# A change to a kernel

A Trainium2 kernel in Tile. Each change is traced through the code before it is run; then its result is given, and at the end why.

## The inputs

From the reference program:

~~~python
D_MODEL = 1024
BATCH = 1
SEQ = 256
DEPTH = 2
GRID_W = 64
CTX_LEN = 256
HEAD_DIM = 64
ROPE_BASE = 10000.0
EPS = 1e-6
NEG_INF = -1e30
Q_BLOCK = 128
MLA_HEADS = 8
MLA_NOPE = 64
MLA_ROPE = 32
MLA_V = 64
MLA_Q_RANK = 256
MLA_KV_RANK = 128
MLA_IN = MLA_Q_RANK + MLA_KV_RANK + MLA_ROPE
NA_HEADS = 8
NA_KR_MAX = 8
NA_KC = 16
NA_CB = 16
NA_KB = 2 * NA_KC
SWA_HEADS = 16
SWA_KV_HEADS = 2
SWA_WINDOW = 128
SWA_BLOCK = 128
D_FF = (-(-8 * D_MODEL // 3) + 255) // 256 * 256
EVEN_IN = MLA_IN + 3 * NA_HEADS * HEAD_DIM
EVEN_OUT = MLA_HEADS * MLA_V + NA_HEADS * HEAD_DIM
ODD_IN = (SWA_HEADS + 2 * SWA_KV_HEADS) * HEAD_DIM
ODD_OUT = SWA_HEADS * HEAD_DIM
N_EVEN = (DEPTH + 1) // 2
N_ODD = DEPTH // 2
GROUP_WIDTH = D_MODEL // 4
N_GROUPS = 5
MIX_WIDTH = N_GROUPS * GROUP_WIDTH
POOL_WINDOWS = (2, 4, 8, 16)
POOL_CH = GROUP_WIDTH // len(POOL_WINDOWS)
CONV_WIDTH = 31
SHORT_CONV_WIDTH = 3
DIFF_HEADS = 4
DIFF_HEAD_DIM = GROUP_WIDTH // (2 * DIFF_HEADS)
MEM_HEADS = 4
def setup_inputs(seed=0):
    out = dict(first_inputs(seed))
    for name, value in second_inputs(seed + 1).items():
        if name != "x":
            out[name + "_2"] = value
    return out
def setup_inputs(seed=0):
    import zlib
    import numpy as np
    out = dict(_drawn_inputs(seed))
    spreads = {}
    factors = {'mla_q_norm': 8.0,
     'mla_kv_norm': 8.0,
     'na_rel_bias': 8.0,
     'swa_sinks': 8.0,
     'conv_ln_g_2': 5.105,
     'conv_ln_b_2': 5.705,
     'diff_qk_norm_2': 6.627,
     'diff_subln_2': 6.081,
     'mem_norm_2': 4.293,
     'mem_qk_norm_2': 3.991,
     'group_norm_2': 2.784,
     'norm_ffn_2': 7.885}
    for name, (base, spread) in spreads.items():
        noise = np.random.default_rng([zlib.crc32(name.encode()), seed]).standard_normal(out[name].shape)
        drawn = base * np.exp(spread * noise) if base else spread * noise
        out[name] = jnp.asarray(drawn.astype(out[name].dtype))
    for name, factor in factors.items():
        out[name] = (out[name] * factor).astype(out[name].dtype)
    return out
~~~

## The kernel

This version passes the check below. Parts that the changes do not touch are left out, as marked.

~~~python
import math
from contextlib import ExitStack
import numpy as np
import concourse.bacc as _bacc
import concourse.bass as bass
import concourse.tile as tile
from concourse import mybir
from concourse.bass_utils import run_bass_kernel_spmd
FT = mybir.dt.float32
FR = mybir.dt.float32r
F16 = mybir.dt.float16
BF = mybir.dt.bfloat16
# ... lines 13 to 15 left out
OP = mybir.AluOpType
AX = mybir.AxisListType
# ... lines 18 to 22 left out
WCH = 1024
# ... lines 24 to 28 left out
NSLOT = 88
# ... lines 30 to 54 left out
NA = 64
GCH = (0, 64, 128)
# ... lines 57 to 63 left out
class Builder:
# ... lines 65 to 69 left out
    def pool(self, name, bufs=1, **kw):
        return self.tc.tile_pool(name=name, bufs=bufs, **kw)
    def stream(self, src, w=WCH, lo_on=None):
        nc = self.nc
        raw = self.wp.tile([128, WCH], FT, name="raw", bufs=3)
# ... lines 75 to 84 left out
    def bank(self, tag, dt=FT):
        return self.pp.tile([128, 512], dt, name=tag, tag=tag, bufs=self.psb[tag])
    def mm3(self, out, wh, wl, xh, xl, start, stop):
        mm = self.nc.tensor.matmul
        mm(out, wh, xh, start=start, stop=False)
        mm(out, wh, xl, start=False, stop=False)
        mm(out, wl, xh, start=False, stop=stop)
# ... lines 92 to 126 left out
    def rs1(self, sets, T=256, pre=True):
        nc, V, sp = self.nc, self.nc.vector, self.sp
        nt = T // 128
        n = sum(m.shape[-1] for _, m in sets)
        cs = self.bank("C")
# ... lines 132 to 154 left out
        with self.tc.high_priority(offset=self.hpo):
            V.tensor_scalar(v[:, :N], cs[:, :N], EPS, None, op0=OP.add)
            self.newton(y[:, :N], v[:, :N], t_[:, :N])
        return yf, offs, n, nt
    def tiny(self):
        return (self.sp.tile([128, 32], FT, name="rs_v", bufs=2), self.sp.tile([128, 32], I32, name="rs_y", bufs=6),
                self.sp.tile([128, 32], FT, name="rs_t", bufs=2))
    def newton(self, y, v, t_):
        V = self.nc.vector
        yf = y.bitcast(FT)
        V.tensor_scalar(y, v.bitcast(I32), 1, None, op0=OP.logical_shift_right)
        V.tensor_scalar(y, y, -1, 0x5F3759DF, op0=OP.mult, op1=OP.add)
        V.tensor_scalar(v, v, -0.5, None, op0=OP.mult)
        for _ in range(3):
            V.tensor_tensor(out=t_, in0=yf, in1=yf, op=OP.mult)
            V.tensor_tensor(out=t_, in0=t_, in1=v, op=OP.mult)
            V.scalar_tensor_tensor(yf, t_, 1.5, yf, op0=OP.add, op1=OP.mult)
    def sums_final(self, X, g1):
        nc, V, sp = self.nc, self.nc.vector, self.sp
        cs = self.bank("C")
        acc = [None, None]
        for k in range(8):
            for j in range(2):
                sq = sp.tile([128, 256], FT, name="sq", bufs=3)
                nc.scalar.activation(sq, X[:, k], AF.Square, scale=g1[:, k:k + 1] if j else 1.0)
                if acc[j] is not None:
                    V.tensor_tensor(out=acc[j], in0=sq, in1=acc[j], op=OP.add)
                else:
                    acc[j] = sp.tile([128, 256], FT, name="fm", bufs=2)
                    V.tensor_copy(acc[j], sq)
        for j in range(2):
            for t in range(2):
                nc.tensor.matmul(cs[:, 2 * j + t:2 * j + t + 1], acc[j][:, t * 128:t * 128 + 128], self.c1024,
# ... lines 188 to 190 left out
        with self.tc.high_priority(offset=self.hpo):
            V.tensor_scalar(v[:, 0:2], cs[:, 0:2], EPS, None, op0=OP.add)
            V.scalar_tensor_tensor(v[:, 2:4], v[:, 0:2], EPS, cs[:, 2:4], op0=OP.mult, op1=OP.add)
            self.newton(y[:, 0:4], v[:, 0:4], t_[:, 0:4])
        return yf, [(2, 1), (0, 1)], 1, 2
    def scaled(self, dst, ps, r):
        if r is None:
            self.nc.scalar.copy(dst, ps)
        else:
            self.nc.vector.tensor_tensor(out=dst, in0=ps, in1=r, op=OP.mult)
    def norm_lin(self, X, gain, src, n, u, xh, xl, evac, final=None):
        nc, V = self.nc, self.nc.vector
        uh, ul = u
        for k in range(8):
            nc.scalar.activation(uh[:, k], X[:, k], AF.Copy, scale=gain[:, k:k + 1])
            V.scalar_tensor_tensor(ul[:, k], X[:, k], gain[:, k:k + 1], uh[:, k].bitcast(FT),
                                   op0=OP.mult, op1=OP.subtract)
        box = []
        def h1():
            box.append(self.sums(X) if final is None else self.sums_final(X, final))
        def h2():
            box[:] = self.rs2(box[0])
            r = self.sp.tile([128, 256], FT, name="rr", bufs=1)
            nc.scalar.copy(r, box[0])
            box.append(r)
            for k in range(8):
                t = self.sp.tile([128, self.SW], FT, name="nt", bufs=3)[:, :256]
                V.scalar_tensor_tensor(t, X[:, k], gain[:, k:k + 1], box[0], op0=OP.mult, op1=OP.mult)
# ... lines 219 to 221 left out
        self.lin(src, n, uh, ul, slice(0, 256), 256, ev, lead=NLD, hooks={NL[0]: h1, NL[1]: h2})
        if final is not None:
            for k in range(8):
                V.scalar_tensor_tensor(X[:, k], X[:, k], final[:, k:k + 1], box[1], op0=OP.mult, op1=OP.mult)
    def rs2(self, st):
        nc, V, sp = self.nc, self.nc.vector, self.sp
# ... lines 228 to 230 left out
        bank, used = None, 512
        R = {}
        for j, (o, g) in enumerate(offs):
            if used + T > 512:
                bank, used = self.bank("B"), 0
            if g > 1 and j % 2 == 0:
                w = sum(x[1] for x in offs[j:j + 2])
                for t in range(nt):
                    R[t] = sp.tile([128, self.SW], FT, name="nt", bufs=3)[:, :128 * w // g]
                    (V.tensor_copy if RC[t] == "v" else nc.scalar.copy)(
                        R[t].rearrange("p (g k) -> p g k", g=w),
                        yf[:, t * n + o:t * n + o + w, None].to_broadcast([128, w, 128 // g]))
            for t in range(nt):
                c = t * n + o
                if g == 1:
                    st = yf[:, c:c + 1].to_broadcast([128, 128])
                else:
                    st = R[t][:, (j % 2) * 128:(j % 2) * 128 + 128]
                nc.tensor.matmul(bank[:, used + t * 128:used + t * 128 + 128], st, self.ident, start=True, stop=True)
            res.append(bank[:, used:used + T])
            used += T
        return res
    def split(self, hi, lo, src, he="s", le="v"):
        nc = self.nc
        if he == "s":
            nc.scalar.copy(hi, src)
# ... lines 257 to 260 left out
    def sums(self, X):
        return self.rs1([([X[:, k] for k in range(8)], self.c1024)])
    def norm_mod(self, H, l, b0, xh, xl, vs=None, st=None):
        nc, M = self.nc, self.M
        for v in vs or range(len(H)):
            X = H[v]
            r, = self.rs2(self.sums(X) if st is None else st)
            st = None
            s = slice(v * 256, v * 256 + 256)
            for k in range(8):
                t = self.sp.tile([128, self.SW], FT, name="nt", bufs=3)[:, :256]
                nc.vector.scalar_tensor_tensor(t, X[:, k], M[:, l, b0 + 8 + k, v:v + 1], r, op0=OP.mult, op1=OP.mult)
                nc.scalar.activation(xh[:, k, s], t, AF.Identity, bias=M[:, l, b0 + k, v:v + 1], scale=1.0)
                nc.vector.scalar_tensor_tensor(xl[:, k, s], t, M[:, l, b0 + k, v:v + 1],
                                               xh[:, k, s].bitcast(FT), op0=OP.add, op1=OP.subtract)
    def norm_gain(self, X, gain, xh, xl, T=256, keep=None):
        nc = self.nc
        X = X if isinstance(X, list) else [X[:, k] for k in range(8)]
        r, = self.rstd([(X, self.c1024)], T)
        for k in range(8):
            if keep is None:
                t = self.sp.tile([128, self.SW], FT, name="nt", bufs=3)[:, :T]
            else:
                t = keep[:, k, :T]
            nc.vector.scalar_tensor_tensor(t, X[k], gain[:, k:k + 1], r, op0=OP.mult, op1=OP.mult)
            if xh is not None:
                self.split(xh[:, k, :T], xl[:, k, :T], t, le="g" if k % 2 else "v")
    def run(self):
        nc = self.nc
        with ExitStack() as ctx:
            self.ctx = ctx
            ctx.enter_context(self.tc.nc.allow_low_precision("f32r parts of exact splits"))
            self.cp = ctx.enter_context(self.pool("consts"))
            self.wp = ctx.enter_context(self.pool("weights"))
            self.psb = {"A": 4, "B": 2, "C": 2}
# ... lines 296 to 299 left out
            X = self.cp.tile([128, 8, 256], FT, name="X")
            with self.pool("small1") as self.sp:
                self.SW = 512
                self.first(X)
            if self.stop in ("att0", "mid0", "l0", "mid1"):
                return
            with self.pool("small2") as self.sp:
                self.SW = 256
                self.iotaf = self.sp.tile([128, 128], FT, name="iotaf")
                nc.gpsimd.iota(self.iotaf, pattern=[[1, 128]], base=0, channel_multiplier=0,
                               allow_small_or_imprecise_dtypes=True)
                self.iota16 = self.sp.tile([128, 128], F16, name="iota16")
                nc.vector.tensor_copy(self.iota16, self.iotaf)
                for l in range(DEPTH):
                    self.mixer(l, X)
                    if self.stop in (f"cat{l}", f"xm{l}"):
                        return
                    self.peer(l, X)
                    if self.stop == f"x{l + 1}":
                        break
    def setup(self):
# ... lines 321 to 327 left out
        self.ident, self.ones256 = self.mats[:, 0:128], self.mats[:, 128:256]
# ... lines 329 to 334 left out
    def mods_setup(self, hp):
        nc = self.nc
        self.cb = hp.tile([128, 2, 1024], FT, name="cb")
        self.cs = self.cp.tile([128, 8, 2], FT, name="cs")
        nc.scalar.activation(self.cs, self.c, AF.Silu)
    def mods(self, l, n, hooks=()):
        nc = self.nc
        ps = self.bank("B")
        for c in range(4):
            raw = self.wp.tile([128, WCH], FT, name="raw", bufs=3)
            nc.sync.dma_start(raw, self.i["modw"][l, n, c])
            for kk in range(2):
                k = 2 * c + kk
                nc.tensor.matmul(ps[0:2], self.cs[:, k], raw[:, kk * 512:kk * 512 + 512], start=k == 0, stop=k == 7)
            if (n, c) in hooks:
                hooks[n, c]()
        row = self.rowp.tile([2, 512], FT, name="row", bufs=2)
        nc.scalar.copy(row, ps[0:2])
        p2 = self.bank("C")
        for b in range(4):
            nc.tensor.matmul(p2[:, 2 * b:2 * b + 2], row[:, b * 128:b * 128 + 128], self.ident[0:2, 0:2],
                             start=True, stop=True)
        nc.vector.tensor_tensor(out=self.M[:, l, 4 * n:4 * n + 4, :],
                                in0=p2[:, :8].rearrange("p (a b) -> p a b", b=2),
                                in1=self.MB[:, l, 4 * n:4 * n + 4, None].to_broadcast([128, 4, 2]), op=OP.add)
    def mod_cols(self, l, b, vs=(0, 1)):
        nc = self.nc
        if self.mp is None:
            raw = self.wp.tile([128, WCH], FT, name="raw", bufs=3)
        else:
            raw = self.mp.tile([128, WCH], FT, name="mraw", bufs=2)
        self.tc.keep_in_program_order(nc.sync.dma_start(raw, self.i["modt"][l, b]))
        for v in vs:
            if self.mp is None:
                j = self.jp.tile([128, WCH], BF, name="junk", bufs=1)
            else:
                j = self.sp.tile([128, WCH], BF, name="junk", tag="nt", bufs=3)
            nc.vector.scalar_tensor_tensor(j, raw, 1.0, self.cb[:, v], op0=OP.mult, op1=OP.mult,
                                           accum_out=self.M[:, l, b, v:v + 1])
        if b % 8 == 7:
            s, v1 = slice(b - 7, b + 1), vs[-1] + 1
            nc.vector.tensor_tensor(out=self.M[:, l, s, :v1], in0=self.M[:, l, s, :v1],
                                    in1=self.MB[:, l, s, None].to_broadcast([128, 8, v1]), op=OP.add)
    def more_mods(self, n):
        for _ in range(n):
            if self.todo:
                self.mod_cols(*self.todo.pop(0))
    def attend(self, S, nk, scale, V, o, sink=None):
        nc, sp, ap = self.nc, self.sp, self.atp
        st = sp.tile([128, 10], FT, name="st", bufs=4)
        w = nk * 128
        for q in range(2):
            nc.vector.reduce_max(st[:, q:q + 1], S[q], axis=AX.X)
        if sink is not None:
            nc.vector.tensor_scalar(st[:, 0:2], st[:, 0:2], scale, sink, op0=OP.mult, op1=OP.max)
            nc.vector.tensor_scalar(st[:, 2:4], st[:, 0:2], -1.0, None, op0=OP.mult)
        else:
            nc.vector.tensor_scalar(st[:, 2:4], st[:, 0:2], -scale, None, op0=OP.mult)
        e = ap.tile([128, 2, 512], FT, name="e", bufs=2)
        for q in range(2):
            nc.scalar.activation(e[:, q, :w], S[q], AF.Exp, bias=st[:, 2 + q:3 + q], scale=scale,
                                 accum_out=st[:, 4 + q:5 + q])
        if sink is not None:
            nc.scalar.activation(st[:, 8:10], st[:, 2:4], AF.Exp, bias=sink, scale=1.0)
            nc.vector.tensor_tensor(out=st[:, 4:6], in0=st[:, 4:6], in1=st[:, 8:10], op=OP.add)
        nc.vector.reciprocal(st[:, 6:8], st[:, 4:6])
        for q in range(2):
            nc.vector.tensor_scalar(e[:, q, :w], e[:, q, :w], st[:, 6 + q:7 + q], None, op0=OP.mult)
        pts = ap.tile([128, 4, 256], FT, name="pts", bufs=2)
        for kp in range(nk // 2):
            pt = self.bank("C")
            for kk in range(2):
                for q in range(2):
                    nc.tensor.transpose(pt[:, kk * 256 + q * 128:kk * 256 + q * 128 + 128],
                                        e[:, q, (2 * kp + kk) * 128:(2 * kp + kk) * 128 + 128], self.ident)
            dst = pts[:, 2 * kp:2 * kp + 2].rearrange("p a b -> p (a b)")
# ... lines 411 to 416 stand in the diff
        hl = fp.tile([128, NFB, T], FR, name="hl")
        gate = {}
        def evac(n, ps):
            if n % 2 == 0:
                s = self.sp.tile([128, self.SW], FT, name="nt", bufs=3)
                nc.scalar.activation(s[:, :T], ps[:, :T], AF.Silu)
                gate[0] = s
            else:
                f = n // 2
                h = self.sp.tile([128, self.SW], FT, name="nt", bufs=3)
                nc.vector.tensor_tensor(out=h[:, :T], in0=gate[0][:, :T], in1=ps[:, :T], op=OP.mult)
                self.split(hh[:, f], hl[:, f], h[:, :T], he="v")
        return hh, hl, evac
    def swiglu_down(self, l, H, T, hh, hl, mid=None):
        nc, i, M = self.nc, self.i, self.M
        for n in range(8):
            ps = self.bank("A")
            W = []
            for c in range(3):
                k0 = c * 8
                k1 = min(k0 + 8, NFB)
                W.append(self.stream(i["w_down"][l, n, :, k0 * 128:k1 * 128], (k1 - k0) * 128))
            w = 256 if n == 7 else T
            for v in range(T // w):
                c = slice(v * w, v * w + w)
                for k in range(NFB):
                    hi, lo = W[k // 8]
                    s = slice((k % 8) * 128, (k % 8) * 128 + 128)
                    self.mm3(ps[:, c], hi[:, s], lo[:, s], hh[:, k, c], hl[:, k, c], k == 0, k == NFB - 1)
                    if v == 1 and k == MIDK and mid is not None:
                        mid()
                for u in ((v,) if n == 7 else range(T // 256)):
                    s = slice(u * 256, u * 256 + 256)
                    nc.vector.scalar_tensor_tensor(H[u][:, n], ps[:, s], M[:, l, 40 + n, u:u + 1], H[u][:, n],
                                                   op0=OP.mult, op1=OP.add)
# ... lines 452 to 457 left out
    def first(self, X):
        nc, i, tc = self.nc, self.i, self.tc
        with ExitStack() as ctx:
            hp = ctx.enter_context(self.pool("hres"))
            C = hp.tile([128, 8, 256], FT, name="HC")
            H = [X, C]
            self.mods_setup(hp)
            self.todo = [(0, b) for b in range(16, 40)]
            with self.pool("mraws") as self.mp:
                self.att0(H, hp)
            self.mp = None
            if self.stop in ("att0", "mid0"):
                return
            with self.pool("ffn0") as fp:
# ... lines 472 to 475 left out
                hh, hl, evac = self.swiglu(512, fp)
                self.todo = [(0, b) for b in range(40, 48)] + [(1, b) if b < 16 else (1, b, (0,)) for b in range(48)]
                def mid():
                    self.st = self.sums(X)
# ... lines 480 to 484 left out
                self.swiglu_down(0, H, 512, hh, hl, mid)
# ... lines 486 to 490 left out
            self.mv = kv.tile([128, 2, 256], FT, name="mv")
            self.memctx = ExitStack()
            mp = self.memctx.enter_context(self.pool("mem0", side="right"))
            self.mt = [mp.tile([128, 4, 256], FT, name=f"mt{j}") for j in range(2)]
            self.mh = mp.tile([128, 8, 256], FR, name="mh")
            self.ml = mp.tile([128, 8, 256], FR, name="ml")
            self.kt = mp.tile([128, 2, 256], FT, name="kt")
            self.att1(H, hp)
            if self.stop == "mid1":
                self.dump(X)
                return
            with self.pool("ffn1") as fp:
                xh = fp.tile([128, 8, 256], FR, name="xh")
                xl = fp.tile([128, 8, 256], FR, name="xl")
                self.norm_mod([X], 1, 24, xh, xl, st=self.st)
                hh, hl, evac = self.swiglu(256, fp)
                self.lin(i["w_gu"][1], 2 * NFB, xh, xl, slice(0, 256), 256, evac, lead=3)
                self.mem_kn(0, self.kt)
                self.swiglu_down(1, [X], 256, hh, hl)
    def start(self, H, xr, xh, xl):
        nc, i, M = self.nc, self.i, self.M
        V = nc.vector
        src = (i["x0"], i["c0"])
        with self.pool("rowp") as self.rowp:
            for b in (8, 32):
                V.tensor_scalar(self.MB[:, :, b:b + 8], self.MB[:, :, b:b + 8], 1.0, None, op0=OP.add)
# ... lines 517 to 529 left out
        for k in range(8):
            for v in range(2):
                c = slice(v * 256, v * 256 + 256)
                sc, sh = M[:, 0, 8 + k, v:v + 1], M[:, 0, k, v:v + 1]
                nc.scalar.activation(xh[:, k, c], xr[:, k, c], AF.Identity, bias=sh, scale=sc)
                V.tensor_scalar(xr[:, k, c], xr[:, k, c], sc, sh, op0=OP.mult, op1=OP.add)
                e = V if (2 * k + v) % 3 else nc.gpsimd
                e.tensor_tensor(out=xl[:, k, c], in0=xr[:, k, c], in1=xh[:, k, c].bitcast(FT), op=OP.subtract)
        self.lo_pat = "gv"
    def att0(self, H, hp):
        nc, i, tc = self.nc, self.i, self.tc
        with self.pool("att0") as ap:
            self.atp = ap
            xh = ap.tile([128, 8, 512], FR, name="xh")
# ... lines 544 to 551 stand in the diff
            full = slice(0, 512)
            with self.pool("mla_in") as ip:
                rc = ip.tile([128, 2, 256], FT, name="rc")
                self.tc.keep_in_program_order(nc.sync.dma_start(rc, i["rope0"]))
                pq = nv[:, 0:3]
                qh = ip.tile([128, 3, 512], FR, name="qh")
                ql = ip.tile([128, 3, 512], FR, name="ql")
                def ev_q(n, ps):
                    nc.scalar.copy(pq[:, n], ps)
                self.lin(i["w_mla"], 3, xh, xl, full, 512, ev_q, lead=3)
                krt = nv[:, 3]
                def ev_r(n, ps):
                    nc.scalar.copy(krt[64:96], ps[64:96])
# ... lines 565 to 568 left out
                def rot(v):
# ... lines 570 to 573 left out
                    nc.vector.tensor_tensor(out=v, in0=t, in1=u, op=OP.add)
# ... lines 575 to 583 left out
                def norm2(v):
                    c = slice(v * 256, v * 256 + 256)
                    rr = self.rs2(st[v])
                    for b in range(3):
                        t = self.sp.tile([128, self.SW], FT, name="nt", bufs=3)[:, :256]
                        nc.vector.scalar_tensor_tensor(t, pq[:, b, c], self.col("q_norm", 3)[:, b:b + 1], rr[b // 2],
                                                       op0=OP.mult, op1=OP.mult)
                        self.split(qh[:, b, c], ql[:, b, c], t)
                def rope_k():
                    rot(krt[64:96, None, 0:256])
                    for h in range(8):
                        nc.gpsimd.tensor_copy(mk[64:96, h], krt[64:96])
                def naqk(j):
                    def ev_n(n, ps):
                        n += 2 * j
                        d = nq[:, n] if n < 4 else nk[:, n - 4]
                        nc.scalar.copy(d, ps)
                        self.more_mods(MQ)
                    self.lin(i["w_naqk"][2 * j:2 * j + 2], 2, xh, xl, full, 512, ev_n)
                def q_up(c):
                    hi, lo = self.stream(i["w_qup"][c], 768)
                    for hh in range(4):
                        h = 4 * c + hh
                        ps = self.bank("A")
# ... lines 608 to 614 stand in the diff
                        ps = self.bank("A")
                        s = slice(h * 64, h * 64 + 64)
                        self.mm3(ps[:64], hi[:, s], lo[:, s], qh[:, 2], ql[:, 2], True, True)
                        nc.scalar.copy(mk[:64, h], ps[:64])
                def uv():
                    hi, lo = st["kv"]
                    for t in range(4):
                        ps = self.bank("A")
                        s = slice(t * 128, t * 128 + 128)
                        self.mm3(ps, qh[:, 2, s], ql[:, 2, s], hi[:, 512:], lo[:, 512:], True, True)
                        nc.scalar.copy(mv[:, t], ps)
                def rope_q():
                    with self.tc.high_priority(offset=self.hpo):
                        for h in range(8):
                            rot(mq[64:96, h:h + 1, 0:256])
                def nav():
                    pv = [self.bank("A") for _ in range(4)]
                    self.lo_pat = NVP
                    for c in range(4):
                        hi, lo = self.stream(i["w_nav"][c])
                        for t in range(4):
                            s = slice(t * 128, t * 128 + 128)
                            for kk in range(2):
                                k = 2 * c + kk
                                ws = slice(kk * 512, kk * 512 + 512)
                                self.mm3(pv[t], xh[:, k, s], xl[:, k, s], hi[:, ws], lo[:, ws], k == 0, k == 7)
                        self.more_mods(MN)
                    for t in range(4):
                        nc.scalar.copy(nv[:, t], pv[t])
                steps = {"kr": kr, "cb": cb, "rk": rope_k, "uk": uk, "uv": uv, "rq": rope_q, "nv": nav}
# ... lines 645 to 652 left out
            with self.pool("att0b") as bp:
                self.atp = bp
                oh = ap.tile([128, 8, 512], FR, name="xh")
                ol = ap.tile([128, 8, 512], FR, name="xl")
                mask = bp.tile([128, 256], FT, name="mask")
                nc.sync.dma_start(mask, i["na_mask"])
                id8 = bp.tile([128, 128], FT, name="id8")
                nc.vector.tensor_scalar(id8, self.ident, 8.0, None, op0=OP.mult)
                def parts(q, k, n):
                    hi, lo = (self.wp.tile([128, WCH], FR, name=y, bufs=4) for y in ("hi", "lo"))
                    for j, x in enumerate((q, k)):
                        c = slice(j * 512, j * 512 + 512)
                        self.split(hi[:n, c], lo[:n, c], x, le=ALE[j])
                    return hi[:, :512], lo[:, :512], hi[:, 512:], lo[:, 512:]
                for nb, blk in enumerate(BORD):
# ... lines 668 to 713 stand in the diff
                        self.more_mods(24)
                if self.stop == "att0":
                    self.dump(oh.bitcast(FT))
                    return
                M = self.M
                def ev_o(n, ps, vs):
                    for v in vs:
                        s = slice(v * 256, v * 256 + 256)
                        nc.vector.scalar_tensor_tensor(H[v][:, n], ps[:, s], M[:, 0, 16 + n, v:v + 1], H[v][:, n],
                                                       op0=OP.mult, op1=OP.add)
                def mid():
                    self.st = self.sums(H[0])
                self.lin(i["w_eout"], 8, oh, ol, full, 512, ev_o, last=3, mid=mid)
                if self.stop == "mid0":
                    self.dump2(H)
    def att1(self, H, hp):
        nc, i, tc, M = self.nc, self.i, self.tc, self.M
        with self.pool("att1") as ap:
            self.atp = ap
# ... lines 733 to 738 left out
            mask = ap.tile([128, 2, 128], FT, name="mask")
            nc.sync.dma_start(mask, i["swa_mask"])
            maskb = ap.tile([128, 2, 128], BF, name="maskb")
            idb = ap.tile([128, 128], BF, name="idb")
            qh = ap.tile([128, 8, 256], FR, name="qh")
            ql = ap.tile([128, 8, 256], FR, name="ql")
            kf = ap.tile([128, 512], FT, name="kf")
            kh = ap.tile([128, 512], FR, name="kh")
            kl = ap.tile([128, 512], FR, name="kl")
            vt = ap.tile([128, 512], FT, name="vt")
            v = ap.tile([128, 4, 128], FT, name="v")
            sink = ap.tile([128, 16], FT, name="sink")
            nc.sync.dma_start(sink, i["sinks"])
            sh = [j ^ 16 for j in range(32)]
            cos, sin = rc[:, 0], rc[:, 1]
            def rot(dst, src):
# ... lines 755 to 759 left out
                nc.vector.tensor_tensor(out=dst, in0=t, in1=u, op=OP.add)
            def ev_kv(n, ps):
                if n == 0:
                    kr = ap.tile([128, 256], FT, name="kr")
                    nc.scalar.copy(kr, ps[:, 0:256])
                    nc.scalar.copy(kf[:, 256:512], ps[:, 256:512])
                    rot(kf[:, 0:256], kr)
                    self.split(kh, kl, kf)
                else:
                    nc.scalar.copy(vt, ps)
                    pt = self.bank("C")
                    for t in range(4):
                        nc.tensor.transpose(pt[:, t * 128:t * 128 + 128], vt[:, t * 128:t * 128 + 128], self.ident)
                    nc.vector.tensor_copy(v.rearrange("p a b -> p (a b)"), pt)
            def ev_q(n, ps):
                qr = ap.tile([128, 256], FT, name="qr", bufs=2)
                nc.scalar.copy(qr, ps[:, :256])
                qf = ap.tile([128, 256], FT, name="qf", bufs=2)
                rot(qf, qr)
                self.split(qh[:, n], ql[:, n], qf, le=QLE[n % len(QLE)])
# ... lines 780 to 784 left out
            steps = {"sc": sum_c, "nc": lambda: self.norm_mod(H, 1, 0, xh, xl, (1,), st[0]),
                     "kv": lambda: self.lin(i["w_okv"], 2, xh, xl, slice(0, 512), 512, ev_kv)}
            for k in ASEQ1:
                if k in steps:
                    steps[k]()
                else:
                    q_proj(int(k[1]), int(k[2]))
            nc.scalar.copy(maskb, mask)
            nc.scalar.copy(idb, self.ident)
            oh = ap.tile([128, 8, 512], FR, name="xh")
            ol = ap.tile([128, 8, 512], FR, name="xl")
            for b in range(8):
# ... lines 797 to 815 stand in the diff
                                               op0=OP.mult, op1=OP.add)
            self.lin(i["w_oout"], 8, oh, ol, slice(0, 256), 256, ev_o)
            def mid():
                self.st = self.sums(H[0])
            self.mem_k(0, self.kt, self.mh, self.ml, mid)
    def memnorm(self, l, mt, mh, ml):
        nc = self.nc
        for j in range(2):
            nc.sync.dma_start(mt[j], self.i["memT"][:, 4 * j:4 * j + 4])
        self.norm_gain([m[:, k] for m in mt for k in range(4)], self.col(f"2{l}mem_norm", 8), mh, ml)
    def mem_k(self, l, kt, mh, ml, mid=None):
        for n in range(2):
            self.lin(self.i["w_mk"][l, n:n + 1], 1, mh, ml, slice(0, 256), 256,
                     lambda _, ps: self.nc.scalar.copy(kt[:, n], ps[:, :256]))
            if n == 0 and mid is not None:
# ... lines 831 to 833 left out
    def mem_v(self, l, mh, ml):
        self.nform(self.i["w_mv"][l], mh, ml, lambda t, ps: self.nc.scalar.copy(self.mv[:, t], ps[:, :256]), "A")
    def nform(self, src, xh, xl, evac, tag):
        nc = self.nc
        mm = nc.tensor.matmul
        ps = [self.bank(tag) for _ in range(2)]
        for c in range(2):
            hi, lo = self.stream(src[c])
            for t in range(2):
                s = slice(t * 128, t * 128 + 128)
                for kk in range(4):
                    k = 4 * c + kk
                    ws = slice(kk * 256, kk * 256 + 256)
                    mm(ps[t][:, :256], xh[:, k, s], hi[:, ws], start=k == 0, stop=False)
                    mm(ps[t][:, :256], xl[:, k, s], hi[:, ws], start=False, stop=False)
                    mm(ps[t][:, :256], xh[:, k, s], lo[:, ws], start=False, stop=k == 7)
        for t in range(2):
            evac(t, ps[t])
    def head_norm(self, items):
        rr = self.rstd([([src], mat) for src, _, mat, _ in items])
        for r, (src, dst, _, gain) in zip(rr, items):
            self.nc.vector.scalar_tensor_tensor(dst, src, gain, r, op0=OP.mult, op1=OP.mult)
    def mixer(self, l, X):
# ... lines 857 to 860 left out
        with self.pool(f"mix{l}") as p, ExitStack() as late:
# ... lines 862 to 875 left out
            qk = p.tile([128, 4, 256], FT, name="qk")
# ... lines 877 to 886 left out
            def ev_in(n, ps, r=None):
                if n < 4:
                    self.scaled(qk[:, n], ps, r)
                elif n < 8:
                    if r is not None:
                        t = self.sp.tile([128, self.SW], FT, name="nt", bufs=3)[:, :256]
# ... lines 893 to 899 left out
                elif n < 10:
                    nc.scalar.copy(mqt[:, n - 8], ps)
                elif n < 12:
                    nc.scalar.copy(up[:, n - 10, 8:264], ps)
                else:
                    b = n % 2
                    if n < 14:
                        nc.scalar.copy(cg[:, b], ps)
                    elif n < 16:
                        nc.vector.tensor_tensor(out=zp[:, b, 1:257], in0=cg[:, b], in1=ps, op=OP.mult)
                    else:
# ... lines 911 to 913 left out
                        for t in (1, 2):
                            nc.vector.scalar_tensor_tensor(y, zp[:, b, t:t + 256], w[:, 3 * b + t:3 * b + t + 1], y,
                                                           op0=OP.mult, op1=OP.add)
# ... lines 917 to 920 left out
            with self.pool(f"mixu{l}") as pu:
                u = [pu.tile([128, 8, 256], FR, name=n) for n in ("uh", "ul")]
                self.norm_lin(X, gain, i["w_in2"][l, 0:NM], NM, u, xh, xl, ev_in, final)
            q = self.atp = late.enter_context(self.pool(f"mixq{l}"))
            D, dnorm = self.diff(l, q, qkn, dv, lam, cat)
            cf = self.conformer(l, q, hp, cat)
            def heads1(k, items):
                st[k] = self.rs1([([src], mat) for src, _, mat, _ in items]), items
            def heads2(k):
                h, items = st.pop(k)
                for r, (src, dst, _, gain) in zip(self.rs2(h), items):
# ... lines 932 to 936 left out
            def group(g):
# ... lines 938 to 940 left out
                for b in range(2):
                    t = self.sp.tile([128, self.SW], FT, name="nt", bufs=3)
# ... lines 943 to 946 left out
                for m in range(4):
                    bank = self.bank("A")
                    for n in (2 * m, 2 * m + 1):
                        s = slice(n * 128, n * 128 + 128)
                        ps = bank[:, (n % 2) * 256:(n % 2) * 256 + 256]
                        for b, (hi, lo) in enumerate(W):
                            self.mm3(ps, hi[:, s], lo[:, s], ch[:, b], cl[:, b], b == 0, b == 1)
                    x = X[:, 2 * m:2 * m + 2].rearrange("p a b -> p (a b)")
                    nc.vector.tensor_tensor(out=x, in0=bank, in1=x, op=OP.add)
# ... lines 956 to 959 left out
            steps = {
                "qk": lambda: None,
                "hq": lambda: heads1("hq", [(qk[:, n], qkn[:, n], self.c32,
                                             self.col(o + ("diff_q" if n < 2 else "diff_k"))) for n in range(4)]),
                "hn": lambda: heads2("hq"),
                "dv": lambda: self.nform(i["w_dv"][l], xh, xl, lambda t, ps: nc.scalar.copy(dv[:, t], ps[:, :256]),
                                         "A"),
                "cg": lambda: lin(NM, 8) if NM < 8 else None,
                "mq": lambda: lin(8, 10), "up": lambda: lin(10, 12), "sa": lambda: lin(12, 15),
                "sb": lambda: lin(15, 18),
                "mh": lambda: heads1("mh", [(mqt[:, n], mqn[:, n], self.c64, self.col(o + "mem_q"))
                                            for n in range(2)]),
                "mn": lambda: heads2("mh"), "mv": mem_v,
                "dh": lambda: heads1("dh", dnorm), "dn": lambda: heads2("dh"),
                "cv0": lambda: cf[0](0), "cv1": lambda: cf[0](1), "cm": cf[1], "cn": cf[2],
                "po": lambda: self.pooling(l, q, up, cat),
# ... lines 976 to 988 left out
            if self.stop == f"xm{l}":
                self.dump(X)
        self.lo_pat = old
    def lam(self, l, p):
# ... lines 993 to 998 left out
        nc.vector.tensor_reduce(out=s[:, 0:2], in_=pr, axis=AX.X, op=OP.add)
        nc.scalar.activation(s[:, 2:4], s[:, 0:2], AF.Exp)
        init = 0.8 - 0.6 * math.exp(-0.3 * l)
        nc.vector.scalar_tensor_tensor(s[:, 0:1], s[:, 2:3], init, s[:, 3:4], op0=OP.add, op1=OP.subtract)
        nc.vector.tensor_scalar(s[:, 1:2], s[:, 0:1], -1.0, None, op0=OP.mult)
        return s[:, 1:2]
    def conformer(self, l, p, hp, cat):
# ... lines 1006 to 1009 left out
        st = []
        def taps(b):
            c = b * CONV_W
            part = None
            for t in range(CONV_W - PTAPS, CONV_W):
                pr = p.tile([128, 256], FT, name="cpr", bufs=3)
                nc.scalar.activation(pr, hp[:, b, t:t + 256], AF.Copy, scale=w[:, c + t:c + t + 1])
                if part is not None:
                    nc.gpsimd.tensor_tensor(out=pr, in0=pr, in1=part, op=OP.add)
                part = pr
            nc.vector.tensor_scalar(acc[:, b], hp[:, b, 0:256], w[:, c:c + 1], None, op0=OP.mult)
            for t in range(1, CONV_W - PTAPS):
                nc.vector.scalar_tensor_tensor(acc[:, b], hp[:, b, t:t + 256], w[:, c + t:c + t + 1], acc[:, b],
                                               op0=OP.mult, op1=OP.add)
            if part is not None:
                nc.vector.tensor_tensor(out=acc[:, b], in0=acc[:, b], in1=part, op=OP.add)
# ... lines 1026 to 1047 left out
    def diff(self, l, p, qkn, dv, lam, cat):
# ... lines 1049 to 1052 left out
        scale = 32.0 ** -0.5
# ... lines 1054 to 1058 left out
        po = {}
        def head(h):
            b, hh = divmod(h, 2)
# ... lines 1062 to 1065 left out
            for q in range(2):
                S = self.bank("A")
# ... lines 1068 to 1071 left out
                st = self.sp.tile([128, 10], FT, name="st", bufs=4)
# ... lines 1073 to 1077 left out
                for j in range(2):
                    nc.scalar.activation(e[:, j], e[:, j], AF.Exp, bias=st[:, 2 + j:3 + j], scale=scale,
                                         accum_out=st[:, 4 + j:5 + j])
# ... lines 1081 to 1083 left out
            pt = self.bank("C")
# ... lines 1085 to 1088 left out
            pts = p.tile([128, 2, 256], FT, name="dpt", bufs=2)
# ... lines 1090 to 1096 left out
    def memattn(self, b, mqn, cat):
        nc = self.nc
        po = self.bank("B")
        for hh in range(2):
            hs = slice(hh * 64, hh * 64 + 64)
            h = 2 * b + hh
            S = []
            sb = self.bank("A")
# ... lines 1105 to 1139 left out
    def peer(self, l, X):
# ... lines 1141 to 1144 left out
        mm = nc.tensor.matmul
        with self.pool(f"peer{l}") as p:
# ... lines 1147 to 1198 left out
            with self.pool(f"vp{l}") as vp:
                acc = [[self.bank("A") for _ in range(2)] for _ in range(2)]
                act.append(vp.tile([128, NSLOT - NA, 256], FT, name="act1"))
# ... lines 1202 to 1204 left out
                def gbuild(c, g):
                    eq = OP.is_equal
                    c0, c1 = GCH[c], GCH[c + 1]
# ... lines 1208 to 1250 left out
                def finish(t):
# ... lines 1252 to 1258 left out
                    for b in range(2):
                        pt = self.bank("C")
# ... lines 1261 to 1310 left out
    def route(self, rp, sc, t, rt):
        nc = self.nc
        V = nc.vector
# ... lines 1314 to 1357 left out
        def parts():
            ii = rp.tile([128, 2, 8, 16], I32, name="ii")
            V.tensor_copy(ii[:, 0], ix)
            V.tensor_scalar(ii[:, 1], ii[:, 0], 127, None, op0=OP.bitwise_and)
            V.tensor_scalar(ii[:, 0], ii[:, 0], 7, None, op0=OP.logical_shift_right)
            V.tensor_copy(res[:, 0:2], ii)
            V.tensor_tensor(out=be, in0=bv, in1=bv[:, :, 0:1].to_broadcast([128, 8, 16]), op=OP.subtract)
# ... lines 1365 to 1370 left out
    def route_end(self, rp, rb, t, rt):
        nc = self.nc
        V = nc.vector
# ... lines 1374 to 1376 left out
        V.tensor_reduce(out=sm, in_=be, axis=AX.X, op=OP.add)
        V.reciprocal(sm, sm)
        V.scalar_tensor_tensor(res[:, 2], be, GSC, sm[:, :, None].to_broadcast([128, 8, 16]), op0=OP.mult, op1=OP.mult)
        pt = self.bank("C")
# ... lines 1381 to 1410 left out
def _consts():
    eye = np.eye(128, dtype=np.float32)
    one = lambda n, w: np.full((128, w), np.float32(1) / np.float32(n))
    blk = lambda n: np.kron(np.eye(128 // n, dtype=np.float32), np.ones((n, 1), np.float32)) / np.float32(n)
    mats = np.concatenate([eye, one(256, 128), one(1024, 1), one(256, 1), one(128, 1), blk(64), blk(32)], 1)
    t = np.arange(256)
    rows, cols = (t // 64).astype(np.float32), (t % 64).astype(np.float32)
# ... lines 1418 to 1432 left out
    qc, kc = np.arange(128) % 64, np.arange(256) % 64
    st = np.clip(qc - 8, 0, 48)
# ... lines 1435 to 1539 left out
~~~

## The check

Each version is built for the chip and then run in the instruction-level simulator with its race detector on. The run must end, and the outputs must be finite and agree with the reference within bounds. A version can fail by a data race, a semaphore race, a deadlock, NaN or inf, wrong values, a read of memory that it has not written, or a refusal by the build. The simulator fills memory that was never written with NaN and refuses most reads of bytes that still belong to an earlier tile. Tile gives a tile its slot at its first write; tiles of one tag take their slots in the order in which the code first writes them, while other ready work may be reordered; a deadlock over slots is found when the kernel is built.

## Change 1, to the kernel above

~~~diff
--- before.py
+++ after.py
@@ -411,6 +411,54 @@
             nc.scalar.copy(dst, pt)
         for k in range(nk):
             nc.tensor.matmul(o, V(k), pts[:, k], start=k == 0, stop=k == nk - 1)
+    def attend2(self, S, nk, scale, V, po, sinks=None):
+        nc, ap = self.nc, self.atp
+        st = self.sp.tile([128, 5, 4], FT, name="st2", bufs=3)
+        w = nk * 128
+        for g in range(2):
+            for q in range(2):
+                nc.vector.reduce_max(st[:, 0, 2 * g + q:2 * g + q + 1], S[g][q], axis=AX.X)
+        if sinks is not None:
+            for g in range(2):
+                c = slice(2 * g, 2 * g + 2)
+                nc.vector.tensor_scalar(st[:, 0, c], st[:, 0, c], scale, sinks[g], op0=OP.mult, op1=OP.max)
+            nc.vector.tensor_scalar(st[:, 1], st[:, 0], -1.0, None, op0=OP.mult)
+        else:
+            nc.vector.tensor_scalar(st[:, 1], st[:, 0], -scale, None, op0=OP.mult)
+        e = ap.tile([128, 2, 2, 512], FT, name="e", bufs=2)
+        for g in range(2):
+            for q in range(2):
+                c = 2 * g + q
+                nc.scalar.activation(e[:, g, q, :w], S[g][q], AF.Exp, bias=st[:, 1, c:c + 1], scale=scale,
+                                     accum_out=st[:, 2, c:c + 1])
+        if sinks is not None:
+            for g in range(2):
+                c = slice(2 * g, 2 * g + 2)
+                nc.scalar.activation(st[:, 4, c], st[:, 1, c], AF.Exp, bias=sinks[g], scale=1.0)
+            nc.vector.tensor_tensor(out=st[:, 2], in0=st[:, 2], in1=st[:, 4], op=OP.add)
+        nc.vector.reciprocal(st[:, 3], st[:, 2])
+        for g in range(2):
+            for q in range(2):
+                c = 2 * g + q
+                nc.vector.tensor_scalar(e[:, g, q, :w], e[:, g, q, :w], st[:, 3, c:c + 1], None, op0=OP.mult)
+        pts = ap.tile([128, 2, 4, 256], FT, name="pts", bufs=2)
+        for g in range(2):
+            for kp in range(nk // 2):
+                pt = self.bank("C")
+                for kk in range(2):
+                    for q in range(2):
+                        k = 2 * kp + kk
+                        nc.tensor.transpose(pt[:, kk * 256 + q * 128:kk * 256 + q * 128 + 128],
+                                            e[:, g, q, k * 128:k * 128 + 128], self.ident)
+                nc.scalar.copy(pts[:, g, 2 * kp:2 * kp + 2].rearrange("p a b -> p (a b)"), pt)
+        for k in range(nk):
+            for g in range(2):
+                nc.tensor.matmul(po[g * 64:g * 64 + 64, :256], V(g, k), pts[:, g, k], start=k == 0, stop=k == nk - 1)
+    def scores2(self, S, Q, K, last):
+        mm = self.nc.tensor.matmul
+        for a, b in ((0, 0), (0, 1), (1, 0)):
+            for g in range(2):
+                mm(S[g], Q[g][a], K[g][b], start=a + b == 0, stop=last and a == 1)
     def swiglu(self, T, fp):
         nc = self.nc
         hh = fp.tile([128, NFB, T], FR, name="hh")
@@ -544,8 +592,10 @@
             xl = ap.tile([128, 8, 512], FR, name="xl")
             nqk = ap.tile([128, 8, 512], FT, name="nqk")
             self.start(H, nqk, xh, xl)
-            mq = ap.tile([96, 8, 512], FT, name="mq")
-            mk = ap.tile([96, 8, 512], FT, name="mk")
+            mq = ap.tile([128, 8, 512], FT, name="mq")
+            mk = ap.tile([128, 8, 512], FT, name="mk")
+            for m in (mq, mk):
+                nc.gpsimd.memset(m[96:128], 0.0)
             mv = ap.tile([128, 4, 512], FT, name="mv")
             nq, nk = nqk[:, 0:4], nqk[:, 4:8]
             nv = ap.tile([128, 4, 512], FT, name="nv")
@@ -608,7 +658,7 @@
                         for k in range(2):
                             s = slice((hh * 2 + k) * 96, (hh * 2 + k) * 96 + 96)
                             self.mm3(ps[:96], hi[:, s], lo[:, s], qh[:, k], ql[:, k], k == 0, k == 1)
-                        nc.scalar.copy(mq[:, h], ps[:96])
+                        nc.scalar.copy(mq[:96, h], ps[:96])
                 def uk():
                     hi, lo = st["kv"] = self.stream(i["w_ukv"])
                     for h in range(8):
@@ -668,46 +718,41 @@
                     qk = {}
                     if blk >= 4:
                         qk[0] = qk[1] = parts(nq[:, blk - 4], nk[:, blk - 4], 128)
+                    heads = [2 * (blk % 4) + g for g in range(2)]
+                    if blk < 4:
+                        qk = [parts(mq[:, h], mk[:, h], 128) for h in heads]
+                        scale, vv, rows = 96.0 ** -0.5, mv, [slice(0, 128)] * 2
+                    else:
+                        scale, vv, rows = 0.125, nv, [slice(0, 64), slice(64, 128)]
                     for cs, part in ((0, "l"), (256, "c")):
                         po = self.bank("B")
-                        for hh in range(2):
-                            if blk < 4:
-                                h = 2 * blk + hh
-                                ps_ = slice(0, 96)
-                                if part == "l":
-                                    qk[hh] = parts(mq[:, h], mk[:, h], 96)
-                                scale = 96.0 ** -0.5
-                                V = mv
-                            else:
-                                h = 2 * (blk - 4) + hh
-                                ps_ = slice(hh * 64, hh * 64 + 64)
-                                scale = 0.125
-                                V = nv
-                            nkc, k0 = (2, 2) if part == "c" else (4, 0)
-                            bias = None
-                            if blk >= 4 and part == "l":
-                                bias = bp.tile([128, 2, 256], FT, name="bias", bufs=2)
-                                nc.sync.dma_start(bias, i["na_bias"][h])
-                                nc.gpsimd.tensor_tensor(out=bias, in0=bias, in1=mask[:, None].to_broadcast([128, 2, 256]),
+                        nkc, k0 = (2, 2) if part == "c" else (4, 0)
+                        bias = None
+                        if blk >= 4 and part == "l":
+                            bias = []
+                            for h in heads:
+                                bt = bp.tile([128, 2, 256], FT, name="bias", bufs=3)
+                                nc.sync.dma_start(bt, i["na_bias"][h])
+                                nc.gpsimd.tensor_tensor(out=bt, in0=bt, in1=mask[:, None].to_broadcast([128, 2, 256]),
                                                         op=OP.add)
-                            S = []
-                            for q in range(2):
-                                if part == "l":
-                                    s = self.bank("A")
-                                elif q == 0:
-                                    sb = self.bank("A")
-                                    s = sb[:, 0:256]
-                                else:
-                                    s = sb[:, 256:512]
-                                qs, ks = slice(cs + q * 128, cs + q * 128 + 128), slice(k0 * 128, 512)
-                                qh, ql, kh, kl = qk[hh]
-                                self.mm3(s[:, :nkc * 128], qh[ps_, qs], ql[ps_, qs], kh[ps_, ks], kl[ps_, ks], True,
+                                bias.append(bt)
+                        S = [[], []]
+                        if part == "c":
+                            sb = [self.bank("A") for _ in range(2)]
+                        for q in range(2):
+                            if part == "l":
+                                sb = [self.bank("A") for _ in range(2)]
+                            qs, ks = slice(cs + q * 128, cs + q * 128 + 128), slice(k0 * 128, 512)
+                            o = slice(0, 512) if part == "l" else slice(q * 256, q * 256 + 256)
+                            self.scores2([x[:, o] for x in sb], [(qk[g][0][rows[g], qs], qk[g][1][rows[g], qs])
+                                                                 for g in range(2)],
+                                         [(qk[g][2][rows[g], ks], qk[g][3][rows[g], ks]) for g in range(2)],
                                          bias is None)
+                            for g in range(2):
                                 if bias is not None:
-                                    nc.tensor.matmul(s[:, 0:256], id8, bias[:, q], start=False, stop=True)
-                                S.append(s[:, :nkc * 128])
-                            self.attend(S, nkc, scale, lambda k, V=V, h=h, k0=k0: V[:, k0 + k, h * 64:h * 64 + 64],
-                                        po[hh * 64:hh * 64 + 64, :256])
+                                    nc.tensor.matmul(sb[g][:, 0:256], id8, bias[g][:, q], start=False, stop=True)
+                                S[g].append(sb[g][:, o])
+                        self.attend2(S, nkc, scale, lambda g, k: vv[:, k0 + k, heads[g] * 64:heads[g] * 64 + 64], po)
                         self.split(oh[:, blk, cs:cs + 256], ol[:, blk, cs:cs + 256], po[:, :256])
                     self.more_mods(MA)
                     if nb == 7:
@@ -797,19 +842,18 @@
                 if b == MEMB:
                     self.memnorm(0, self.mt, self.mh, self.ml)
                 po = self.bank("B")
-                for g in range(2):
-                    ps_ = slice(g * 64, g * 64 + 64)
-                    S = []
-                    for qc in range(2):
-                        s = self.bank("A")
-                        qs = slice(qc * 128, qc * 128 + 128)
-                        self.mm3(s, qh[ps_, b, qs], ql[ps_, b, qs], kh[ps_], kl[ps_], True, False)
-                        c0 = (1 - qc) * 128
-                        nc.tensor.matmul(s[:, c0:c0 + 128], idb, maskb[:, qc], start=False, stop=True)
-                        S.append(s)
-                    h = g * 8 + b
-                    self.attend(S, 4, 0.125, lambda k, g=g: v[:, k, g * 64:g * 64 + 64],
-                                po[g * 64:g * 64 + 64, :256], sink=sink[:, h:h + 1])
+                S = [[], []]
+                for qc in range(2):
+                    sb = [self.bank("A") for _ in range(2)]
+                    qs = slice(qc * 128, qc * 128 + 128)
+                    rows = [slice(g * 64, g * 64 + 64) for g in range(2)]
+                    self.scores2(sb, [(qh[r, b, qs], ql[r, b, qs]) for r in rows], [(kh[r], kl[r]) for r in rows], False)
+                    c0 = (1 - qc) * 128
+                    for g in range(2):
+                        nc.tensor.matmul(sb[g][:, c0:c0 + 128], idb, maskb[:, qc], start=False, stop=True)
+                        S[g].append(sb[g])
+                self.attend2(S, 4, 0.125, lambda g, k: v[:, k, g * 64:g * 64 + 64], po,
+                             sinks=[sink[:, g * 8 + b:g * 8 + b + 1] for g in range(2)])
                 self.split(oh[:, b, :256], ol[:, b, :256], po[:, :256])
             def ev_o(n, ps):
                 nc.vector.scalar_tensor_tensor(H[0][:, n], ps[:, :256], M[:, 1, 16 + n, 0:1], H[0][:, n],
~~~

### Trace

1. Hunks in order.
 - Hunk 1 adds `attend2`: tag `st2` (bufs=3, `[128, 5, 4]`), tag `e` now `[128, 2, 2, 512]`, tag `pts` now `[128, 2, 4, 256]`, two C banks, and interleaved writes to `po`. It also adds `scores2`.
 - Hunk 2 widens `mq` and `mk` from 96 to 128 partitions and zeroes rows 96:128 on GpSimd.
 - Hunk 3 narrows the q_up copy to `mq[:96, h]`.
 - Hunk 4 rewrites the att0 score loop: two heads together, A banks in pairs, `bias` bufs 2 to 3.
 - Hunk 5 does the same in att1, with sinks.

2. Product order in `scores2`. `mm3` issues wh·xh, wh·xl, wl·xh. The new loop `((0, 0), (0, 1), (1, 0))` issues Q hi·K hi, Q hi·K lo, Q lo·K hi. `parts` returns q hi, q lo, k hi, k lo; Q takes entries 0 and 1, K takes 2 and 3. `start=a + b == 0` is true only on the first product, and `stop=last and a == 1` only on the third. The three terms and their flags match.

3. Do the paired groups clear each other's written bits? In scores, g=0 writes `sb[0]` and g=1 writes `sb[1]`, which are separate banks. In part "c", q=0 fills columns 0:256 of each bank and finishes before q=1 starts in 256:512, so nothing is still accumulating when bits are cleared. In `po`, g=0 writes partitions 0:64 and g=1 writes 64:128 of one bank, interleaved over k. The Trainium skill's PSUM page says a start clears only the bank's quadrants that the matmul writes, so the starts for quadrants 0,1 and 2,3 are independent.

4. Row tiles. For `blk >= 4`, g=0 reads rows 0:64 and g=1 rows 64:128, which are different row tiles, but their outputs lie in different banks. The V matmuls contract over all 128 rows, so the two writers of `po` differ only in column tile. No two row tiles share a bank at once.

5. A banks. Part "l" takes two for q=0 and two for q=1, four of four, and they are released after the Exp reads. Part "c" then takes two. `attend2` needs only C and B beyond that. The reductions and Exps wait on nothing later than the scores, so no circular wait appears. `bias` holds two tiles per block in three slots; each is released after its two `id8` matmuls. The `hi`/`lo` tags hold two tiles of four for an MLA block.

6. Are rows 96:128 written before `parts(mq[:, h], mk[:, h], 128)` reads them? `nc.gpsimd.memset(m[96:128], 0.0)` covers all 8 heads and 512 columns of both. Rows 0:96 of `mq` come from `nc.scalar.copy(mq[:96, h], ps[:96])`; `mk` gets 0:64 from uk and 64:96 from rope_k. GpSimd may write SBUF. Zero rows add zero to the scores. The reads are covered.

7. `attend2` arithmetic. Columns c = 0, 1, 2, 3 stand for (g,q) = (0,0), (0,1), (1,0), (1,1). With sinks, `st[:, 0]` becomes max(scale·m, sink) and `st[:, 1]` its negation. The sums go in `st[:, 2]`, and exp(sink − m) in `st[:, 4]` is added. The reciprocal goes in `st[:, 3]`. `sink[:, g * 8 + b...]` equals the old `h = g * 8 + b`. The lambda reads `vv`, `k0` and `heads` within the same trip, so late binding does no harm.

8. Space in att0b. Here `self.atp = bp`, so the growth lands there. Old `e` was 2·512·4 = 4096 bytes in 2 slots, 8192; the new one is 2·2·512·4 = 8192 in 2 slots, 16384. `pts` likewise goes from 8192 to 16384. `bias` goes from 2·2048 = 4096 to 6144. The growth is 18432 bytes per partition. `mq` and `mk` do not grow, since a tile reserves its bytes on all 128 partitions.

9. Is there room? Per-partition bytes of the printed tiles live while att0b is open:
 - att0: `xh` 16384, `xl` 16384, `nqk` 16384, `mq` 16384, `mk` 16384, `mv` 8192, `nv` 8192: 98304. `oh` and `ol` reuse the `xh` and `xl` tags.
 - att0b: `mask` 1024, `id8` 512, `e` 16384, `pts` 16384, `bias` 6144: 40448.
 - weights: `raw` 3·4096, `hi` 4·4096, `lo` 4·4096: 45056.
 - `X` 8192, `HC` 8192, `cb` 8192.
 - mraws, open around `self.att0(H, hp)`: `mraw` 2·4096 = 8192.
 - small1: `nt` with SW = 512, 3·2048 = 6144.
 The sum is 98304 + 40448 + 45056 + 24576 + 8192 + 6144 = 222720 bytes, 217.5 KiB, before the constants (`mats`, `M`, `MB`) and the `rs_*` tiles.

10. Against the limit. The Trainium skill's SBUF page gives 224 KiB active on trn2, about 208 KiB after the descriptor scratch, which is 212992 bytes. The printed part alone is 9728 bytes over. Could the old version have fitted by the same count? 222720 − 18432 = 204288 bytes, 199.5 KiB, which leaves about 8.5 KiB for the unlisted constants; that is consistent with its passing. Could any counted pool be closed by then? mla_in is closed and is not counted. `hres`, `mraws`, `small1`, `weights` and `att0` are all enclosing `with` blocks or entered contexts. The new demand does not fit. The scratch setting itself is in left-out lines; the count uses the default figure.

11. att1. `e` and `pts` add 16384 bytes there too. Part of that pool is left out, so its total cannot be formed; att0 and mraws are closed by then. Its banks run as in step 5: four A for S, then two C slots and one B.

12. Weighing. Logic, flags, banks and zeroed rows all trace clean. The one fault is allocation in att0b: 217.5 KiB of printed tiles against about 208 KiB. It is met at build time, on every schedule, before any instruction runs. The forecast is a build refusal for lack of SBUF space; the doubt left is a non-default scratch size in unseen lines.

Verdict before the run: the build refuses it (chance of passing: 12 in 100).

### Result

The version was refused by the build.

~~~text
ValueError: Not enough space for pool "att0b" with 39.5 kb per partition, max_allocated=0 in MemoryType.SB. There was 22.0625 kb per partition left
  Pool allocated at kernel.py:703
  line 1580, in kernel: Builder(tc, aps, out).run()
  line 290, in run: with ExitStack() as ctx:
~~~

## Trying a fix

Steps 8 and 9 found it: their 40448 bytes are the message's 39.5 kb for "att0b", against 22.0625 left. A repair must save 17.4375 kb: single `e` and `pts` save 16, two `bias` slots 2 more, with heads still paired.

~~~diff
--- before.py
+++ after.py
@@ -426,5 +426,5 @@
         else:
             nc.vector.tensor_scalar(st[:, 1], st[:, 0], -scale, None, op0=OP.mult)
-        e = ap.tile([128, 2, 2, 512], FT, name="e", bufs=2)
+        e = ap.tile([128, 2, 2, 512], FT, name="e", bufs=1)
         for g in range(2):
             for q in range(2):
@@ -442,5 +442,5 @@
                 c = 2 * g + q
                 nc.vector.tensor_scalar(e[:, g, q, :w], e[:, g, q, :w], st[:, 3, c:c + 1], None, op0=OP.mult)
-        pts = ap.tile([128, 2, 4, 256], FT, name="pts", bufs=2)
+        pts = ap.tile([128, 2, 4, 256], FT, name="pts", bufs=1)
         for g in range(2):
             for kp in range(nk // 2):
@@ -732,5 +732,5 @@
                             bias = []
                             for h in heads:
-                                bt = bp.tile([128, 2, 256], FT, name="bias", bufs=3)
+                                bt = bp.tile([128, 2, 256], FT, name="bias", bufs=2)
                                 nc.sync.dma_start(bt, i["na_bias"][h])
                                 nc.gpsimd.tensor_tensor(out=bt, in0=bt, in1=mask[:, None].to_broadcast([128, 2, 256]),
~~~

att0b falls to 1024 + 512 + 8192 + 8192 + 4096 = 22016 bytes, 21.5 kb, under 22.0625. In att1, `e` and `pts` return to their old bytes. Single slots make each Exp wait for the earlier transposes and each `pts` copy for the earlier V matmuls; both depend only on older work. Two `bias` slots hold the one live pair. A fault in the code the build never reached remains the main risk. Chance of passing: 83 in 100.

The patched version passed the check.

The run confirms that `att0b` now fits and the outputs agree, though the patched version was not run on a chip. The patch cures the fault. It gives up the second `e` and `pts` slots, so one trip's Exps wait for the previous trip's transposes. Part of the 17.4375 kb could instead come from an enclosing pool: `mraw`'s second slot in `mraws` is 4 KiB. No run tested the three edits singly.

## Why change 1 failed

The rule is in the message: a pool must fit in what the pools open around it leave. A tag takes its tile's bytes times its `bufs`, so pairing two heads in one tile at an unchanged `bufs` doubles the tag. Before the change, `e` and `pts` held one head per tile, 8 KiB a tag, and `bias` had two slots, so `att0b` needed 21.5 KiB.

On a chip. The build refuses this version, so no program exists and nothing reaches a chip.

The trace in hindsight. The forecast was right, and steps 8 to 10 decided it: the growth of 18432 bytes is right. Two parts rested on what was not printed: the default scratch size behind 212992 bytes, and the constants. On these parts the message settles only the room left. Taking 208 KiB as the limit, that room means 185.9375 KiB used outside `att0b`. Step 9's printed tiles there come to 178, so 7.9375 was unlisted, inside step 10's "about 8.5 KiB". Step 9's list also leaves out the printed `st2`, tiles of 80 bytes in three slots in `small1`, which is too little to change the forecast. Step 11's open total for att1 stays unsettled: the patched version puts `e` and `pts` back at 8 KiB each there.

To carry over. When a change enlarges a tile or raises a tag's `bufs`, multiply out each tag's new bytes per partition and compare the pool's sum with what the pools still open around it leave.
